# Transformer layer: mixed sparse, gated attention, group-routed experts, normalisation, for 256 tokens

A Trainium2 kernel in Tile, and a series of changes to it. Each change is traced through the code, then its result is given.

Weights stream from HBM through `load_piece` into `raw` tiles, and `split_piece` turns each into an F32R copy `hi` on the scalar engine and a remainder `lo` on the vector engine, so that a projection accumulates three matmuls per k-row in each PSUM tile it fills. `proj_T` takes the pieces of `wt` strictly in order through the counter `nt[0]`, and the host list `chunks` fixes what each index holds. The head loops compute scores, a softmax or its relative, transposes and the value matmuls; `store_y` puts the results into `full`, `finish_group` normalises them, and `split_y` writes their two halves into `hi_t` and `lo_t`, where the split of the input stood before. The output projection, a router, token gathers by matmul against `S`, and the experts follow. Dependences between tile accesses order the engines, and a pool slot passes to the next tile of its tag once every accessor of the earlier tile is done.

## The inputs

The reference program's inputs, by name, type and shape:

~~~text
x: float32 [1, 256, 2048]
w_in: float32 [1, 2048, 5688]
cmp_pos_k: float32 [1, 32, 64]
cmp_w1_k: float32 [1, 32, 64, 64]
cmp_w2_k: float32 [1, 64, 64]
cmp_pos_v: float32 [1, 32, 64]
cmp_w1_v: float32 [1, 32, 64, 64]
cmp_w2_v: float32 [1, 64, 64]
fox_forget_bias: float32 [1, 8]
norm_nsa: float32 [1, 1024]
norm_sb: float32 [1, 512]
norm_fox: float32 [1, 512]
w_out: float32 [1, 2048, 2048]
ln1_g: float32 [1, 2048]
ln1_b: float32 [1, 2048]
router_group_w: float32 [1, 2048, 4]
router_group_b: float32 [1, 4]
router_expert_w: float32 [1, 2048, 16]
router_expert_b: float32 [1, 16]
expert_w_gate: float32 [1, 16, 2048, 256]
expert_w_up: float32 [1, 16, 2048, 256]
expert_w_down: float32 [1, 16, 256, 2048]
ln2_g: float32 [1, 2048]
ln2_b: float32 [1, 2048]
~~~

## The kernel

This version passes the check below. Parts that the changes do not touch are left out, as marked.

~~~python
from contextlib import ExitStack
import numpy as np
import concourse.bacc as bacc
import concourse.bass as bass
import concourse.tile as tile
from concourse import mybir
from concourse._compat import with_exitstack
from concourse.bass_utils import run_bass_kernel_spmd
from concourse.masks import make_identity
F32 = mybir.dt.float32
F32R = mybir.dt.float32r
I32 = mybir.dt.int32
U32 = mybir.dt.uint32
AF = mybir.ActivationFunctionType
ALU = mybir.AluOpType
AX = mybir.AxisListType
PSUM = bass.MemoryType.PSUM
DRAM = bass.MemoryType.DRAM
P = 128
T = 256
D = 2048
KT = D // P
HD = 64
NCMP = 15
NG = 4
EPG = 4
DFF = 256
ALPHA = 2.0 ** 0.25
EPS = 1e-5
FAR = 1e33
NEG = -1e30
SLOPE = [float(np.float32(2.0 ** (-8.0 * i / 16.0))) for i in range(1, 17)]
# ... lines 33 to 37 left out
):
    nc = tc.nc
    V, A, G, PE = nc.vector, nc.scalar, nc.gpsimd, nc.tensor
    cst = ctx.enter_context(tc.tile_pool(name="cst", bufs=1))
    wp = ctx.enter_context(tc.tile_pool(name="wp", bufs=3))
    dram = ctx.enter_context(tc.tile_pool(name="dram", bufs=1, space=DRAM))
# ... lines 44 to 46 left out
    def load_piece(src, shape):
        total = nraw[0] + (3 if rawb else 0)
        pool, bufs = (wp, nraw[0]) if nld[0] % total < nraw[0] else (rawb[0], 3)
        nld[0] += 1
        raw = pool.tile([P, 2048], F32, name="raw", bufs=bufs)
        n = int(np.prod(shape))
        v = raw[:, :n]
        if len(shape) == 2:
            v = v.rearrange("p (a b) -> p a b", a=shape[0])
        nc.sync.dma_start(v, src)
        return raw, n, shape
    def split_piece(raw, n, shape):
        hi = wp.tile([P, 2048], F32R, name="hi")
        lo = wp.tile([P, 2048], F32R, name="lo")
        A.activation(hi[:, :n], raw[:, :n], AF.Copy)
        V.tensor_tensor(lo[:, :n], raw[:, :n], hi[:, :n], op=ALU.subtract)
        r = lambda t: t[:, :n].rearrange("p (a b) -> p a b", a=shape[0])
        return r(hi), r(lo)
    def piece(src, shape):
        return split_piece(*load_piece(src, shape))
    A.preload_act_table_set("natural_log_exp_and_others")
    ident = cst.tile([P, P], F32, name="ident")
    make_identity(nc, ident)
    ones = cst.tile([P, P], F32, name="ones")
    V.memset(ones, 1.0)
    epsc = cst.tile([P, 1], F32, name="epsc")
    V.memset(epsc, EPS)
    big = ctx.enter_context(tc.tile_pool(name="big", bufs=1))
    hi_t = big.tile([P, KT * T], F32R, name="hi_t")
    lo_t = big.tile([P, KT * T], F32R, name="lo_t")
    full = big.tile([P, KT * T], F32, name="full")
    by_k = lambda t: t.rearrange("p (k n) -> p k n", k=KT)
    by_t = lambda t: t.rearrange("p (t n) -> p t n", t=2)
    psp = ctx.enter_context(tc.tile_pool(name="psp", bufs=2, space=PSUM))
    def ps_proj():
        return psp.tile([P, 512], F32, name="pj", bufs=2)
    def ps_s():
        return psp.tile([P, 512], F32, name="s", bufs=3)
    def ps_t():
        return psp.tile([P, 512], F32, name="t", bufs=2)
    def ps_o():
        return psp.tile([P, 512], F32, name="o", bufs=1)
    with tc.tile_pool(name="pa", bufs=1) as pa, \
            ExitStack() as ctxa:
        xh, xl = by_k(hi_t), by_k(lo_t)
        w0 = load_piece(wt[0], (KT, P))
        for q in range(4):
            dst = slice(q * 4, q * 4 + 4)
            raw, n, shape = load_piece(xT[:, dst, :], (4, T))
            rv = raw[:, :n].rearrange("p (a b) -> p a b", a=4)
            A.activation(xh[:, dst, :], rv, AF.Copy)
            V.tensor_tensor(xl[:, dst, :], rv, xh[:, dst, :], op=ALU.subtract)
        nt = [0]
        def proj_T():
            h, l = split_piece(*w0) if nt[0] == 0 else piece(wt[nt[0]], (KT, P))
            nt[0] += 1
            ps = ps_proj()
            o = ps[:, :T]
            for k in range(KT):
                PE.matmul(o, h[:, k, :], xh[:, k, :], start=k == 0, stop=False)
                PE.matmul(o, h[:, k, :], xl[:, k, :], start=False, stop=False)
                PE.matmul(o, l[:, k, :], xh[:, k, :], start=False, stop=k == KT - 1)
            return o
        def proj_N(i, dst):
            pss = [ps_proj(), ps_proj()]
            for kq in range(4):
                h, l = piece(wn[i, kq], (4, 512))
                for k4 in range(4):
                    k = kq * 4 + k4
                    for t in range(2):
                        ts = slice(t * P, t * P + P)
                        PE.matmul(pss[t], xh[:, k, ts], h[:, k4, :], start=k == 0, stop=False)
                        PE.matmul(pss[t], xl[:, k, ts], h[:, k4, :], start=False, stop=False)
                        PE.matmul(pss[t], xh[:, k, ts], l[:, k4, :], start=False, stop=k == KT - 1)
            for t in range(2):
                A.activation(dst[:, t, :], pss[t], AF.Copy)
        pctx = ExitStack()
        pw0 = pctx.enter_context(tc.tile_pool(name="pw0", bufs=1))
        dist = pa.tile([P, 384], F32, name="dist")
        idist = pw0.tile([P, 384], I32, name="idist")
# ... lines 127 to 133 left out
        idc = pw0.tile([P, 2, 16], I32, name="idc")
        G.iota(idc, pattern=[[128, 2], [-16, 16]], base=-31, channel_multiplier=1)
        dc = pa.tile([P, 2, 16], F32, name="dc")
# ... lines 137 to 140 left out
        bc = pa.tile([P, 2, 16, 16], F32, name="bc")
        for gp in range(2):
            for h in range(4):
                for half in range(2):
                    s = gp * 8 + h * 2 + half
                    head = (gp * 2 + half) * 4 + h
                    V.tensor_scalar(bc[:, :, s, :], dc, -SLOPE[head], NEG, op0=ALU.mult, op1=ALU.max)
        rowok = pa.tile([P, 2], F32, name="rowok")
        V.memset(rowok, 1.0)
        G.affine_select(out=rowok, in_=rowok, pattern=[[128, 2]], base=-31, channel_multiplier=1,
                        compare_op=ALU.is_ge, fill=0.0)
        lnc = pw0.tile([P, 2, KT], F32, name="lnc")
        nc.scalar.dma_start(lnc, ln1c)
        rwt = pw0.tile([P, KT, 32], F32, name="rwt")
        nc.scalar.dma_start(rwt, rw)
        rbt = pw0.tile([P, 20], F32, name="rbt")
        nc.scalar.dma_start(rbt, rb.to_broadcast([P, 20]))
        gw = cst.tile([P, KT, 32], F32, name="gw")
        bw = pw0.tile([P, KT, 32], F32, name="bw")
        V.tensor_tensor(gw, rwt, lnc[:, 0, :][:, :, None].to_broadcast([P, KT, 32]), op=ALU.mult)
        V.tensor_tensor(bw, rwt, lnc[:, 1, :][:, :, None].to_broadcast([P, KT, 32]), op=ALU.mult)
        crow = pw0.tile([P, 2, 32], F32, name="crow")
        V.tensor_reduce(crow[:, 0, :], gw.rearrange("p k e -> p e k"), axis=AX.X, op=ALU.add)
        V.tensor_reduce(crow[:, 1, :], bw.rearrange("p k e -> p e k"), axis=AX.X, op=ALU.add)
        cps = ps_t()
        PE.matmul(cps[:, 0:64], ones, crow.rearrange("p a b -> p (a b)"), start=True, stop=True)
        cc = cst.tile([P, 2, 20], F32, name="cc")
        V.tensor_copy(cc[:, 0, :], cps[:, 0:20])
        V.tensor_tensor(cc[:, 1, :], cps[:, 32:52], rbt, op=ALU.add)
        sum4 = cst.tile([P, 32], F32, name="sum4")
        V.tensor_tensor(sum4, ident[:, 0:32], ident[:, 32:64], op=ALU.add)
        V.tensor_tensor(sum4, sum4, ident[:, 64:96], op=ALU.add)
        V.tensor_tensor(sum4, sum4, ident[:, 96:128], op=ALU.add)
        rank = cst.tile([P, 16], F32, name="rank")
        ranki = pw0.tile([P, 16], I32, name="ranki")
        G.iota(ranki, pattern=[[-1, 16]], base=16, channel_multiplier=0)
        G.tensor_copy(rank, ranki)
        ut = cst.tile([P, P], F32, name="ut")
        G.affine_select(out=ut, in_=ones, pattern=[[1, P]], base=0, channel_multiplier=-1,
                        compare_op=ALU.is_gt, fill=0.0)
        sif = cst.tile([P, P], F32, name="sif")
        sii = pw0.tile([P, P], I32, name="sii")
        G.iota(sii, pattern=[[1, P]], base=1, channel_multiplier=0)
        G.tensor_copy(sif, sii)
        info = cst.tile([P, 2, 20], F32, name="info")
        tidi = pw0.tile([P, 2], I32, name="tidi")
# ... lines 187 to 190 left out
        blkm = pa.tile([P, 8], F32, name="blkm")
# ... lines 192 to 196 left out
        w2k = pa.tile([HD, 2, HD], F32, name="w2k")
        w2v = pa.tile([HD, HD], F32, name="w2v")
        KC = pa.tile([P, 2, 2, 16], F32, name="KC")
        V.memset(KC, 0.0)
        VZ = pa.tile([P, 2, 8, HD], F32, name="VZ")
        with tc.tile_pool(name="pq", bufs=1) as pq:
            for kv in range(2):
                w1t = pq.tile([P, 16, HD], F32, name="w1t")
                nc.scalar.dma_start(w1t, w1[kv])
                ks = pq.tile([P, 5, T], F32, name="ks")
                G.memset(ks[:, 4, :], 0.0)
                G.memset(ks[HD:P, 0:4, T - 1:T], 0.0)
                post = pq.tile([P, 16], F32, name="post")
# ... lines 210 to 226 left out
                hb = pq.tile([HD, 1], F32, name="hb")
                V.tensor_copy(hb, hp[0:HD, 60:61])
                hx = pq.tile([HD, 64], F32, name="hx")
# ... lines 230 to 232 left out
                u = pq.tile([HD, 64], F32, name="u")
# ... lines 234 to 239 left out
                V.tensor_scalar(u, u, 1.0, None, op0=ALU.add)
                V.reciprocal(u, u)
                hg = pq.tile([HD, 4, 16], F32, name="hg")
                V.tensor_tensor(hg.rearrange("p g n -> p (g n)"), u, hx, op=ALU.mult)
                if kv == 0:
                    kp = ps_s()
                    PE.matmul(kp[:, 0:64], w2k.rearrange("p a b -> p (a b)"), hg.rearrange("p g n -> p (g n)"),
                              start=True, stop=True)
                    kpv = kp[:, 0:64].rearrange("p (gp hf n) -> p gp hf n", gp=2, hf=2)
                    V.tensor_copy(KC[0:64, :, 0, 0:NCMP], kpv[0:64, :, 0, 0:NCMP])
                    V.tensor_copy(KC[64:128, :, 1, 0:NCMP], kpv[64:128, :, 1, 0:NCMP])
                else:
                    hr = pq.tile([HD, 4, 8, 16], F32, name="hr")
                    V.tensor_copy(hr, hg[:, :, None, :].to_broadcast([HD, 4, 8, 16]))
                    vp = ps_s()
                    for g in range(4):
                        PE.matmul(vp[:, g * HD:(g + 1) * HD], hr[:, g, :, :].rearrange("p a b -> p (a b)"),
                                  w2v, start=True, stop=True)
                    vpv = vp[:, 0:256].rearrange("p (gp hf d) -> p gp hf d", gp=2, hf=2)
                    for gp in range(2):
                        V.tensor_tensor(VZ[:, gp].rearrange("p (h hf) d -> p h hf d", hf=2),
                                        vpv[:, gp][:, None, :, :].to_broadcast([P, 4, 2, HD]),
                                        blkm.rearrange("p (h hf) -> p h hf", hf=2)[:, :, :, None].to_broadcast([P, 4, 2, HD]),
                                        op=ALU.mult)
        pctx = ExitStack()
        wsh, wsl = piece(ws, (KT, 72))
        pq = pctx.enter_context(tc.tile_pool(name="pq2", bufs=1))
        sps = ps_proj()
# ... lines 268 to 272 left out
        sm = pq.tile([P, T], F32, name="sm")
        V.tensor_copy(sm[0:72, :], so)
        gt = pa.tile([P, 2, 48], F32, name="gt")
        gps = ps_t()
        for t in range(2):
            PE.transpose(gps[:, t * 48:t * 48 + 48], sm[0:48, t * P:t * P + P], ident[0:48, 0:48])
        gtf = gt.rearrange("p a b -> p (a b)")
        V.tensor_scalar(gtf, gps[:, 0:96], -1.0, 80.0, op0=ALU.mult, op1=ALU.min)
        A.activation(gtf, gtf, AF.Exp)
        V.tensor_scalar(gtf, gtf, 1.0, None, op0=ALU.add)
        V.reciprocal(gtf, gtf)
        gtv = gt.rearrange("p t (g h j) -> p g t h j", g=4, h=4)
        fb = pa.tile([P, 1], F32, name="fb")
        nc.scalar.dma_start(fb[64:72, :], foxb)
        ff = slice(64, 72)
        lf = pq.tile([P, T], F32, name="lf")
        lx = pq.tile([P, T], F32, name="lx")
        V.tensor_scalar(lx[ff], sm[ff], fb[ff], None, op0=ALU.add)
        A.activation(lf[ff], lx[ff], AF.Abs)
        A.activation(lf[ff], lf[ff], AF.Exp, scale=-1.0)
        A.activation(lf[ff], lf[ff], AF.Ln, bias=1.0)
        V.scalar_tensor_tensor(lf[ff], lx[ff], 0.0, lf[ff], op0=ALU.min, op1=ALU.subtract)
        onesr = pq.tile([P, T], F32, name="onesr")
        V.memset(onesr[ff], 1.0)
        cT = pq.tile([P, T], F32, name="cT")
        V.tensor_tensor_scan(cT[ff], onesr[ff], lf[ff], 0.0, ALU.mult, ALU.add)
        cps = ps_t()
        for t in range(2):
            PE.transpose(cps[:, t * 8:t * 8 + 8], cT[ff, t * P:t * P + P], ident[ff, 64:72])
        cq = pa.tile([P, 2, 8], F32, name="cq")
        V.tensor_copy(cq.rearrange("p a b -> p (a b)"), cps[:, 0:16])
        cd = dram.tile([8, T], F32, name="cd")
        nc.scalar.dma_start(cd, cT[ff])
        pctx.close()
        pw = ctxa.enter_context(tc.tile_pool(name="pw", bufs=2))
        qT = pa.tile([P, 8, T], F32, name="qT")
        pcT = pa.tile([P, 2, T], F32, name="pcT")
        def proj_q(c):
            A.activation(qT[:, c, :], proj_T(), AF.Copy, scale=0.125)
        def compressed(gp):
            scv = ps_s()[:, 0:T].rearrange("p (t s n) -> p t s n", t=2, s=8)
            for h in range(4):
                for t in range(2):
                    PE.matmul(scv[:, t, 2 * h:2 * h + 2, :], qT[:, gp * 4 + h, t * P:t * P + P],
                              KC[:, gp, :, :], start=True, stop=True)
            pc = pw.tile([P, 2, 8, 16], F32, name="pc", bufs=1)
            m16 = pw.tile([P, 2, 8], F32, name="m16", bufs=1)
            s16 = pw.tile([P, 2, 8], F32, name="s16", bufs=1)
            V.tensor_tensor(pc, scv, bc[:, :, gp * 8:gp * 8 + 8, :], op=ALU.add)
            V.tensor_reduce(m16, pc, axis=AX.X, op=ALU.max)
            V.tensor_tensor(pc, pc, m16[:, :, :, None].to_broadcast([P, 2, 8, 16]), op=ALU.subtract)
            A.activation(pc, pc, AF.Exp)
            V.tensor_reduce(s16, pc, axis=AX.X, op=ALU.add)
            V.reciprocal(s16, s16)
            V.tensor_tensor(s16, s16, rowok[:, :, None].to_broadcast([P, 2, 8]), op=ALU.mult)
            sv = s16.rearrange("p t (h hf) -> p hf t h", h=4)
            for half in range(2):
                V.tensor_tensor(sv[:, half], sv[:, half], gtv[:, gp * 2 + half, :, :, 0], op=ALU.mult)
            V.tensor_tensor(pc, pc, s16[:, :, :, None].to_broadcast([P, 2, 8, 16]), op=ALU.mult)
            pcp = ps_t()
            for t in range(2):
                PE.transpose(pcp[:, t * P:t * P + P], pc[:, t].rearrange("p s n -> p (s n)"), ident)
            V.tensor_copy(pcT[:, gp, :], pcp[:, 0:T])
        for c in range(4):
            proj_q(c)
        compressed(0)
        SKW = pa.tile([P, 2, 2, 2, T], F32, name="SKW")
        G.memset(SKW[0:64, :, 1, :, :], 0.0)
        G.memset(SKW[64:128, :, 0, :, :], 0.0)
        for br in range(2):
            for gp in range(2):
                o = proj_T()
                A.activation(SKW[0:64, gp, 0, br, :], o[0:64, :], AF.Copy)
                A.activation(SKW[64:128, gp, 1, br, :], o[64:128, :], AF.Copy)
        SVW = pw.tile([P, 2, 512], F32, name="VV")
        proj_N(0, SVW)
        gain = pa.tile([P, KT], F32, name="gain")
        nc.scalar.dma_start(gain, gains)
        yT, yTh, yTl = by_k(full), by_k(hi_t), by_k(lo_t)
        def store_y(c, o, ssq, first):
            A.activation(yT[:, c, :], o, AF.Copy)
            if first:
                A.activation(ssq, o, AF.Square)
            else:
                sq = pw.tile([P, T], F32, name="sq")
                A.activation(sq, o, AF.Square)
                G.tensor_tensor(ssq, ssq, sq, op=ALU.add)
        def finish_group(c0, c1, ssq):
            ps = ps_t()
            PE.matmul(ps[:, :T], ones, ssq, start=True, stop=True)
            rs = pw.tile([P, T], F32, name="rs", bufs=1)
            A.activation(rs, ps[:, :T], AF.Ln, bias=epsc, scale=1.0 / ((c1 - c0) * P))
            A.activation(rs, rs, AF.Exp, scale=-0.5)
            for c in range(c0, c1):
                V.scalar_tensor_tensor(yT[:, c, :], yT[:, c, :], gain[:, c:c + 1], rs, op0=ALU.mult, op1=ALU.mult)
        def split_y(c0, c1):
            for c in range(c0, c1):
                A.activation(yTh[:, c, :], yT[:, c, :], AF.Copy)
                V.tensor_tensor(yTl[:, c, :], yT[:, c, :], yTh[:, c, :], op=ALU.subtract)
        def transposes(blocks, k):
            tp = ps_t()
            for j, b in enumerate(blocks):
                PE.transpose(tp[:, j * P:j * P + P], b, ident)
            pt = pw.tile([P, 384], F32, name="pt", bufs=4)
            if k % 2 == 0:
                A.activation(pt, tp[:, 0:384], AF.Copy)
            else:
                V.tensor_copy(pt, tp[:, 0:384])
            return pt
        ssq = pw.tile([P, T], F32, name="ssq")
        for c in range(8):
            gp, h = c // 4, c % 4
            if c == 4:
                compressed(1)
            s0 = ps_s()
            PE.matmul(s0, qT[:, c, 0:P], SKW[:, gp, :, :, 0:P], start=True, stop=True)
            s1 = [ps_s(), ps_s()]
            for half in range(2):
                PE.matmul(s1[half], qT[:, c, P:T], SKW[:, gp, half, :, :], start=True, stop=True)
            mx = pw.tile([P, 2, 2, 2], F32, name="mx")
            sm8 = pw.tile([P, 2, 2, 2], F32, name="sm8")
            prs = []
            for half in range(2):
                head = (gp * 2 + half) * 4 + h
                bias = pw.tile([P, 384], F32, name="bias")
                G.tensor_scalar(bias, dist, -SLOPE[head], None, op0=ALU.mult)
                pr = pw.tile([P, 2, 384], F32, name="bg", bufs=5)
                prs.append(pr)
                for t in range(2):
                    ks_ = slice(0, 128) if t == 0 else slice(128, 384)
                    for br in range(2):
                        sin = s0[:, (half * 2 + br) * P:(half * 2 + br + 1) * P] if t == 0 else \
                            s1[half][:, br * T:(br + 1) * T]
                        V.tensor_tensor_reduce(pr[:, br, ks_], sin, bias[:, ks_], -1.0, 3e38, ALU.add, ALU.min,
                                               mx[:, half, t, br:br + 1])
                        A.activation(pr[:, br, ks_], pr[:, br, ks_], AF.Exp, bias=mx[:, half, t, br:br + 1],
                                     scale=-1.0, accum_out=sm8[:, half, t, br:br + 1])
            V.reciprocal(sm8, sm8)
            V.tensor_tensor(sm8, sm8, gtv[:, gp * 2:gp * 2 + 2, :, h, 1:3], op=ALU.mult)
            o = ps_o()[:, :T]
            for half in range(2):
                g = gp * 2 + half
                pr = prs[half]
                for t in range(2):
                    ks_ = slice(0, 128) if t == 0 else slice(128, 384)
                    w = 128 if t == 0 else 256
                    V.tensor_tensor(pr[:, :, ks_], pr[:, :, ks_],
                                    sm8[:, half, t, :][:, :, None].to_broadcast([P, 2, w]), op=ALU.mult)
                oh = o[half * 64:half * 64 + 64, :]
                for br in range(2):
                    pt = transposes([pr[:, br, j * P:j * P + P] for j in range(3)], br)
                    vc = slice(br * T + g * HD, br * T + g * HD + HD)
                    PE.matmul(oh, SVW[:, 0, vc], pt[:, 0:T], start=br == 0, stop=False)
                    PE.matmul(oh[:, P:T], SVW[:, 1, vc], pt[:, T:T + P], start=False, stop=False)
                PE.matmul(oh, VZ[:, gp, h * 2 + half, :], pcT[:, gp, :], start=False, stop=True)
            store_y(c, o, ssq, c == 0)
            if c < 4:
                proj_q(c + 4)
        finish_group(0, 8, ssq)
        KBs = []
        for i in range(2):
            kb = pa.tile([P, 2, T], F32, name=f"KB{i}")
# ... lines 435 to 438 left out
        def pair_scores():
            kb = KBs[npair[0] % 2]
            npair[0] += 1
            o = proj_T()
            A.activation(kb[0:64, 0, :], o[0:64, :], AF.Copy)
            A.activation(kb[64:128, 1, :], o[64:128, :], AF.Copy)
            o = proj_T()
            qb = pw.tile([P, T], F32, name="qb")
            A.activation(qb, o, AF.Copy, scale=0.125)
            s0, s1 = ps_s(), ps_s()
            PE.matmul(s0[:, 0:T], qb[:, 0:P], kb[:, :, 0:P], start=True, stop=True)
            PE.matmul(s1, qb[:, P:T], kb, start=True, stop=True)
            return s0[:, 0:T], s1
        def pair_pv(blocks, vt, p, c, ssq, first):
            o = ps_o()[:, :T]
            for half in range(2):
                oh = o[half * 64:half * 64 + 64, :]
                pt = transposes(blocks[half], half)
                vc = slice((2 * p + half) * HD, (2 * p + half + 1) * HD)
                PE.matmul(oh, vt[:, 0, vc], pt[:, 0:T], start=True, stop=False)
                PE.matmul(oh[:, P:T], vt[:, 1, vc], pt[:, T:T + P], start=False, stop=True)
            store_y(c, o, ssq, first)
        seg = pa.tile([P, 768], F32, name="seg")
# ... lines 462 to 464 left out
        SBV = pw.tile([P, 2, 512], F32, name="VV")
        proj_N(1, SBV)
        ssq = pw.tile([P, T], F32, name="ssq")
        for p in range(4):
            s0, s1 = pair_scores()
            e = pw.tile([P, 768], F32, name="bg", bufs=5)
# ... lines 471 to 474 left out
            sp = pw.tile([P, 768], F32, name="bg", bufs=5)
# ... lines 476 to 485 left out
            for dd in (d0, d1):
                G.affine_select(out=dd(e), in_=dd(e), pattern=[[0, 2], [-1, P]], base=0, channel_multiplier=1,
                                compare_op=ALU.is_gt, fill=NEG)
            A.activation(e, e, AF.Exp)
            blocks = [[e[:, half * P:half * P + P], e[:, 256 + half * T:256 + half * T + P],
                       e[:, 256 + half * T + P:256 + half * T + T]] for half in range(2)]
            pair_pv(blocks, SBV, p, 8 + p, ssq, p == 0)
        finish_group(8, 12, ssq)
        FV = pw.tile([P, 2, 512], F32, name="VV")
        proj_N(2, FV)
        ssq = pw.tile([P, T], F32, name="ssq")
        for p in range(4):
            cb = pw.tile([P, 2, T], F32, name="cb")
            nc.scalar.dma_start(cb, cd[2 * p:2 * p + 2, :][None, :, :].to_broadcast([P, 2, T]))
            fbias = pw.tile([P, 2, 384], F32, name="bg", bufs=5)
            for half in range(2):
                hd = 2 * p + half
                for t in range(2):
                    w = P * (t + 1)
                    G.tensor_scalar(fbias[:, half, t * P:t * P + w], cb[:, half, 0:w], -1.0, cq[:, t, hd:hd + 1],
                                    op0=ALU.mult, op1=ALU.add)
            for sl in (slice(0, P), slice(T, T + P)):
                G.affine_select(out=fbias[:, :, sl], in_=fbias[:, :, sl], pattern=[[0, 2], [-1, P]], base=0,
                                channel_multiplier=1, compare_op=ALU.is_ge, fill=NEG)
            s0, s1 = pair_scores()
            if p == 3:
                split_y(0, 12)
            mx = pw.tile([P, 2, 2], F32, name="fmx")
            sm4 = pw.tile([P, 2, 2], F32, name="fsm")
            pr = pw.tile([P, 2, 384], F32, name="bg", bufs=5)
            for half in range(2):
                for t in range(2):
                    ks_ = slice(0, 128) if t == 0 else slice(128, 384)
                    sin = s0[:, half * P:half * P + P] if t == 0 else s1[:, half * T:half * T + T]
                    V.tensor_tensor_reduce(pr[:, half, ks_], sin, fbias[:, half, ks_], -1.0, 3e38, ALU.add, ALU.min,
                                           mx[:, half, t:t + 1])
                    A.activation(pr[:, half, ks_], pr[:, half, ks_], AF.Exp, bias=mx[:, half, t:t + 1],
                                 scale=-1.0, accum_out=sm4[:, half, t:t + 1])
            V.reciprocal(sm4, sm4)
            for t in range(2):
                ks_ = slice(0, 128) if t == 0 else slice(128, 384)
                w = 128 if t == 0 else 256
                V.tensor_tensor(pr[:, :, ks_], pr[:, :, ks_], sm4[:, :, t:t + 1].to_broadcast([P, 2, w]), op=ALU.mult)
            blocks = [[pr[:, half, j * P:j * P + P] for j in range(3)] for half in range(2)]
            pair_pv(blocks, FV, p, 12 + p, ssq, p == 0)
        finish_group(12, 16, ssq)
        split_y(12, 16)
    x1d = dram.tile([T, D], F32, name="x1d")
    rt = ctx.enter_context(tc.tile_pool(name="rt", bufs=1))
    sidx = rt.tile([P, 5], U32, name="sidx")
    gidx = rt.tile([P, 5], U32, name="gidx")
    gsl = rt.tile([P, 5, 20], F32, name="gsl")
    flagi = rt.tile([P, 1], I32, name="flagi")
    govi = rt.tile([P, 1], I32, name="govi")
    xgp = ctx.enter_context(tc.tile_pool(name="xgp", bufs=1))
    xgh = xgp.tile([P, KT, T], F32R, name="xgh")
    xgl = xgp.tile([P, KT, T], F32R, name="xgl")
    lng = xgp.tile([P, D], F32, name="lng")
    lnb = xgp.tile([P, D], F32, name="lnb")
    S = xgp.tile([P, 2, 4, P], F32R, name="S")
    nld[0] = 0
    rawb.append(ctx.enter_context(tc.tile_pool(name="rawb", bufs=3)))
    def norm_rows(src):
        for i, t_ in enumerate((lng, lnb)):
            nc.scalar.dma_start(t_[0:1, :], src[i:i + 1, :])
            G.partition_broadcast(t_, t_[0:1, :], channels=P)
    x1h, x1l = by_t(hi_t), by_t(lo_t)
    def gather(pair):
        for k in range(0, KT, 2):
            for src, dst, e in ((x1h, xgh, 0), (x1l, xgl, 1)):
                ps = (ps_proj if e == 0 else ps_t)()
                for j in range(2):
                    for t in range(2):
                        m = PE.matmul(ps[:, j * T:j * T + T], src[:, t, (k + j) * P:(k + j + 1) * P],
                                      S[:, t, 2 * pair:2 * pair + 2, :], start=t == 0, stop=t == 1)
                        tc.keep_in_program_order(m)
                d = dst[:, k:k + 2, :].rearrange("p a b -> p (a b)")
                if e == 0:
                    A.activation(d, ps, AF.Copy)
                else:
                    V.tensor_copy(d, ps)
    with tc.tile_pool(name="pb", bufs=1) as pb, \
            tc.tile_pool(name="pb2", bufs=2) as pb2:
# ... lines 569 to 571 left out
        bst = pb.tile([P, 2, 4, 6], F32, name="bst")
        lgp = [ps_s(), ps_o()]
        for c in range(4):
            mm = [ps_proj() if c % 2 == 0 else ps_s() for _ in range(2)]
            for kq in range(4):
                h, l = piece(wo[c, kq], (4, 512))
                for k4 in range(4):
                    k = kq * 4 + k4
                    for t in range(2):
                        ts = slice(t * P, t * P + P)
                        PE.matmul(mm[t], yTh[:, k, ts], h[:, k4, :], start=k == 0, stop=False)
                        PE.matmul(mm[t], yTl[:, k, ts], h[:, k4, :], start=False, stop=False)
                        PE.matmul(mm[t], yTh[:, k, ts], l[:, k4, :], start=False, stop=k == KT - 1)
            cs = slice(c * 512, c * 512 + 512)
            for t in range(2):
# ... lines 587 to 591 left out
                vT = pb2.tile([P, 4, P], F32, name="vT")
# ... lines 593 to 596 left out
        lg = pb2.tile([P, T], F32, name="vT")
# ... lines 598 to 602 left out
        mv = pb.tile([P, 2, 2], F32, name="mv")
        for t in range(2):
            V.bn_aggr(mv[:, t, :], bst[:, t, :, :])
        rstd = pb.tile([P, 2], F32, name="rstd")
        A.activation(rstd, mv[:, :, 1], AF.Ln, bias=epsc)
        A.activation(rstd, rstd, AF.Exp, scale=-0.5)
        nmr = pb.tile([P, 2], F32, name="nmr")
        V.scalar_tensor_tensor(nmr, mv[:, :, 0], -1.0, rstd, op0=ALU.mult, op1=ALU.mult)
        L = pb.tile([P, 2, 20], F32, name="L")
# ... lines 612 to 617 left out
        def b3(ap, n):
            return ap[:, :, None].to_broadcast([P, 2, n])
        def first_max(src, n, name):
            m = pb.tile([P, 2], F32, name=name + "m")
            V.tensor_reduce(m, src, axis=AX.X, op=ALU.max)
            eq = pb.tile([P, 2, n], F32, name=name + "e")
            V.tensor_tensor(eq, src, b3(m, n), op=ALU.is_equal)
            V.tensor_tensor(eq, eq, rank[:, None, 0:n].to_broadcast([P, 2, n]), op=ALU.mult)
            r = pb.tile([P, 2], F32, name=name + "r")
            V.tensor_reduce(r, eq, axis=AX.X, op=ALU.max)
            V.tensor_tensor(eq, eq, b3(r, n), op=ALU.is_equal)
            return m, eq
        gm, og = first_max(lgr, 4, "g")
        eg = pb.tile([P, 2, 4], F32, name="eg")
        V.tensor_tensor(eg, lgr, b3(gm, 4), op=ALU.subtract)
        A.activation(eg, eg, AF.Exp)
        gwt = pb.tile([P, 2], F32, name="gwt")
        V.tensor_reduce(gwt, eg, axis=AX.X, op=ALU.add)
        V.reciprocal(gwt, gwt)
        pen = pb.tile([P, 2, 4], F32, name="pen")
        V.tensor_scalar(pen, og, 1.0, 1e30, op0=ALU.subtract, op1=ALU.mult)
        le = pb.tile([P, 2, 16], F32, name="le")
# ... lines 640 to 644 left out
        dd = pb.tile([P, 2], F32, name="dd")
        V.tensor_tensor(dd, m2, m1, op=ALU.subtract)
        A.activation(dd, dd, AF.Exp)
        wa = pb.tile([P, 2], F32, name="wa")
# ... lines 649 to 661 left out
        pm = pb.tile([P, 2, 4], F32, name="pm")
# ... lines 663 to 667 left out
        po = pb.tile([P, 2], F32, name="po")
        V.tensor_reduce(po, pm, axis=AX.X, op=ALU.max)
        V.tensor_scalar(po, po, -128.0, None, op0=ALU.add)
        SO = pb2.tile([P, 2, P], F32, name="vT")
        for t in range(2):
            V.tensor_scalar(SO[:, t, :], sif, po[:, t:t + 1], None, op0=ALU.is_equal)
        cn = pb.tile([P, 4], F32, name="cn")
        V.tensor_scalar(cn, pp[:, 8:12], 128.0, None, op0=ALU.is_gt)
        fl = pb.tile([P, 2], F32, name="fl")
# ... lines 677 to 689 left out
        ti = pb.tile([P, 5], F32, name="ti")
        V.tensor_scalar(ti, gsl[:, :, 16], -1.0, 0.0, op0=ALU.add, op1=ALU.max)
        V.tensor_copy(gidx, ti)
        tz = pb.tile([P, 5], F32, name="tz")
# ... lines 694 to 708 left out
    with tc.tile_pool(name="pm", bufs=1) as pm_, \
            tc.tile_pool(name="pm2", bufs=2) as pm2:
        norm_rows(ln2r)
        nhalf = pm_.tile([P, 1], F32, name="nhalf")
        V.memset(nhalf, -0.5)
        def gate_up(xh_, xl_, sl, srcs, gate):
# ... lines 715 to 722 left out
            hs = pm2.tile([P, DFF], F32, name="hs")
# ... lines 724 to 728 left out
            hh = pm2.tile([P, 2, P], F32R, name="hh")
            hl = pm2.tile([P, 2, P], F32R, name="hl")
# ... lines 731 to 734 left out
        def down(hh, hl, srcs, dps, first, last):
            for half in range(2):
                h, l = piece(srcs[half], (2, 1024))
                for c2 in range(2):
                    o = dps[half * 2 + c2]
                    cs = slice(c2 * 512, c2 * 512 + 512)
                    for k in range(2):
                        PE.matmul(o, hh[:, k, :], h[:, k, cs], start=first and k == 0, stop=False)
                        PE.matmul(o, hl[:, k, :], h[:, k, cs], start=False, stop=False)
                        PE.matmul(o, hh[:, k, :], l[:, k, cs], start=False, stop=last and k == 1)
        def down_psum():
            return [ps_s(), ps_s(), ps_s(), ps_o()]
        def second_norm(dps, xr, gi):
            st = pm2.tile([P, 4, 6], F32, name="st")
# ... lines 749 to 752 left out
            mv2 = pm2.tile([P, 2], F32, name="mv2")
            V.bn_aggr(mv2, st)
            V.tensor_scalar(mv2[:, 1:2], mv2[:, 1:2], EPS, None, op0=ALU.add)
            rs2 = pm2.tile([P, 2], F32, name="rs2")
# ... lines 757 to 765 left out
        def rows(gi):
            xr = by_t(full)[:, gi % 2, :]
            G.indirect_dma_start(out=xr, out_offset=None, in_=x1d,
                                 in_offset=bass.IndirectOffsetOnAxis(ap=gidx[:, gi:gi + 1], axis=0))
            return xr
        def run_expert(i):
            g, e = divmod(i, EPG)
            return gate_up(xgh, xgl, slice(g % 2 * P, g % 2 * P + P), [egu[i, kq] for kq in range(4)],
                           gsl[:, g, i:i + 1])
# ... lines 775 to 789 left out
        with tc.If(flag > 0):
# ... lines 791 to 797 left out
            go = pm2.tile([P, EPG], F32, name="go")
# ... lines 799 to 802 left out
            for e in range(EPG):
                cur = gate_up(xgh, xgl, slice(0, P),
                              [egv[bass.ds(gov, 1), e, kq].rearrange("o p (a b) -> p (o a) b", a=4) for kq in range(4)],
                              go[:, e:e + 1])
                down(*cur, [edv[bass.ds(gov, 1), e, hf].rearrange("o p (a b) -> p (o a) b", a=2) for hf in range(2)],
                     dps, e == 0, e == EPG - 1)
            second_norm(dps, xr, 4)
def kernel(x, w_in, cmp_pos_k, cmp_w1_k, cmp_w2_k, cmp_pos_v, cmp_w1_v, cmp_w2_v, fox_forget_bias,
# ... lines 811 to 815 left out
    def heads_first(t):
        return t.reshape((2, 2, 4, HD) + t.shape[1:]).swapaxes(1, 2).reshape(t.shape)
    def swap_cols(t):
        return heads_first(t.T).T
    nq = swap_cols(w[:, 0:1024])
    ck, cv, sk, sv, wk, wv = (w[:, 1024 + 256 * i:1280 + 256 * i] for i in range(6))
    ng = w[:, 2560:2608]
    sbq, sbk, sbv, fq, fk, fv = (w[:, 2608 + 512 * i:3120 + 512 * i] for i in range(6))
    ffw = w[:, 5680:5688]
    def tpieces(m):
        n = m.shape[1] // P
        return [m[:, i * P:(i + 1) * P].reshape(KT, P, P).transpose(1, 0, 2) for i in range(n)]
    nqp = tpieces(nq)
    chunks = tpieces(ck) + tpieces(cv) + nqp[:4] + tpieces(sk) + tpieces(wk) + nqp[4:]
    for q_, k_ in ((sbq, sbk), (fq, fk)):
        for kc, qc in zip(tpieces(k_), tpieces(q_)):
            chunks += [kc, qc]
    wt = c(np.stack(chunks))
    wn = c(np.stack([m.reshape(4, 4, P, 512).transpose(0, 2, 1, 3)
                     for m in (np.concatenate([sv, wv], 1), sbv, fv)]))
    wsm = np.concatenate([ng, np.zeros((D, 16), w.dtype), ffw], 1).reshape(KT, P, 72).transpose(1, 0, 2)
    pos = np.stack([a(t)[0].reshape(16, 2, HD).transpose(1, 2, 0).reshape(P, 16) for t in (cmp_pos_k, cmp_pos_v)])
# ... lines 838 to 850 left out
    edn = a(expert_w_down)[0].reshape(16, 2, P, 2, 1024).transpose(0, 3, 2, 1, 4)
    xT = x.T.reshape(KT, P, T).transpose(1, 0, 2)
    names = ["x", "xT", "wt", "wn", "ws", "pos", "w1", "w2", "foxb", "gains", "wo",
             "ln1c", "ln1r", "rw", "rb", "egu", "edn", "ln2r"]
# ... lines 855 to 857 left out
    aps = [nc.dram_tensor(k, v.shape, mybir.dt.from_np(v.dtype), kind="ExternalInput").ap() for k, v in feeds.items()]
    o = nc.dram_tensor("out_0_dram", (T, D), F32, kind="ExternalOutput").ap()
# ... lines 860 to 864 left out
~~~

## The check

Each version is built for the chip and then run in the instruction-level simulator with its race detector on. The run must end, and the outputs must be finite and agree with the reference within bounds. A version can fail by a data race (a PSUM bank conflict among them), a semaphore race, a deadlock, NaN or inf, wrong values, a read of memory that it has not written, or a refusal by the build. The simulator fills memory that was never written with NaN and refuses most reads of bytes that still belong to an earlier tile. Tile gives a tile its slot at its first write; tiles of one tag take their slots in the order in which the code first writes them, while other ready work may be reordered; a deadlock over slots is found when the kernel is built.

## Change 1, to the kernel above

~~~diff
--- before.py
+++ after.py
@@ -98,7 +98,7 @@
             V.tensor_tensor(xl[:, dst, :], rv, xh[:, dst, :], op=ALU.subtract)
         nt = [0]
         def proj_T():
-            h, l = split_piece(*w0) if nt[0] == 0 else piece(wt[nt[0]], (KT, P))
+            h, l = piece(wt[nt[0]], (KT, P))
             nt[0] += 1
             ps = ps_proj()
             o = ps[:, :T]
@@ -261,6 +261,14 @@
                                         vpv[:, gp][:, None, :, :].to_broadcast([P, 4, 2, HD]),
                                         blkm.rearrange("p (h hf) -> p h hf", hf=2)[:, :, :, None].to_broadcast([P, 4, 2, HD]),
                                         op=ALU.mult)
+        SKW = pa.tile([P, 2, 2, 2, T], F32, name="SKW")
+        G.memset(SKW[0:64, :, 1, :, :], 0.0)
+        G.memset(SKW[64:128, :, 0, :, :], 0.0)
+        for br in range(2):
+            for gp in range(2):
+                o = proj_T()
+                A.activation(SKW[0:64, gp, 0, br, :], o[0:64, :], AF.Copy)
+                A.activation(SKW[64:128, gp, 1, br, :], o[64:128, :], AF.Copy)
         pctx = ExitStack()
         wsh, wsl = piece(ws, (KT, 72))
         pq = pctx.enter_context(tc.tile_pool(name="pq2", bufs=1))
@@ -305,47 +313,42 @@
         nc.scalar.dma_start(cd, cT[ff])
         pctx.close()
         pw = ctxa.enter_context(tc.tile_pool(name="pw", bufs=2))
-        qT = pa.tile([P, 8, T], F32, name="qT")
-        pcT = pa.tile([P, 2, T], F32, name="pcT")
-        def proj_q(c):
-            A.activation(qT[:, c, :], proj_T(), AF.Copy, scale=0.125)
-        def compressed(gp):
-            scv = ps_s()[:, 0:T].rearrange("p (t s n) -> p t s n", t=2, s=8)
-            for h in range(4):
-                for t in range(2):
-                    PE.matmul(scv[:, t, 2 * h:2 * h + 2, :], qT[:, gp * 4 + h, t * P:t * P + P],
-                              KC[:, gp, :, :], start=True, stop=True)
-            pc = pw.tile([P, 2, 8, 16], F32, name="pc", bufs=1)
-            m16 = pw.tile([P, 2, 8], F32, name="m16", bufs=1)
-            s16 = pw.tile([P, 2, 8], F32, name="s16", bufs=1)
-            V.tensor_tensor(pc, scv, bc[:, :, gp * 8:gp * 8 + 8, :], op=ALU.add)
-            V.tensor_reduce(m16, pc, axis=AX.X, op=ALU.max)
-            V.tensor_tensor(pc, pc, m16[:, :, :, None].to_broadcast([P, 2, 8, 16]), op=ALU.subtract)
-            A.activation(pc, pc, AF.Exp)
-            V.tensor_reduce(s16, pc, axis=AX.X, op=ALU.add)
-            V.reciprocal(s16, s16)
-            V.tensor_tensor(s16, s16, rowok[:, :, None].to_broadcast([P, 2, 8]), op=ALU.mult)
-            sv = s16.rearrange("p t (h hf) -> p hf t h", h=4)
-            for half in range(2):
-                V.tensor_tensor(sv[:, half], sv[:, half], gtv[:, gp * 2 + half, :, :, 0], op=ALU.mult)
-            V.tensor_tensor(pc, pc, s16[:, :, :, None].to_broadcast([P, 2, 8, 16]), op=ALU.mult)
-            pcp = ps_t()
-            for t in range(2):
-                PE.transpose(pcp[:, t * P:t * P + P], pc[:, t].rearrange("p s n -> p (s n)"), ident)
-            V.tensor_copy(pcT[:, gp, :], pcp[:, 0:T])
-        for c in range(4):
-            proj_q(c)
-        compressed(0)
-        SKW = pa.tile([P, 2, 2, 2, T], F32, name="SKW")
-        G.memset(SKW[0:64, :, 1, :, :], 0.0)
-        G.memset(SKW[64:128, :, 0, :, :], 0.0)
-        for br in range(2):
-            for gp in range(2):
-                o = proj_T()
-                A.activation(SKW[0:64, gp, 0, br, :], o[0:64, :], AF.Copy)
-                A.activation(SKW[64:128, gp, 1, br, :], o[64:128, :], AF.Copy)
         SVW = pw.tile([P, 2, 512], F32, name="VV")
         proj_N(0, SVW)
+        qT = pa.tile([P, 8, T], F32, name="qT")
+        for c in range(8):
+            o = proj_T()
+            A.activation(qT[:, c, :], o, AF.Copy, scale=0.125)
+        scp = ps_s()
+        scv = scp.rearrange("p (t s n) -> p t s n", t=2, s=16)
+        for c in range(8):
+            for t in range(2):
+                PE.matmul(scv[:, t, 2 * c:2 * c + 2, :], qT[:, c, t * P:t * P + P],
+                          KC[:, c // 4, :, :], start=True, stop=True)
+        pc = pa.tile([P, 2, 16, 16], F32, name="pc")
+        m32 = pw.tile([P, 2, 16], F32, name="m32", bufs=1)
+        s32 = pw.tile([P, 2, 16], F32, name="s32", bufs=1)
+        V.tensor_tensor(pc, scv, bc, op=ALU.add)
+        V.tensor_reduce(m32, pc, axis=AX.X, op=ALU.max)
+        V.tensor_tensor(pc, pc, m32[:, :, :, None].to_broadcast([P, 2, 16, 16]), op=ALU.subtract)
+        A.activation(pc, pc, AF.Exp)
+        V.tensor_reduce(s32, pc, axis=AX.X, op=ALU.add)
+        V.reciprocal(s32, s32)
+        V.tensor_tensor(s32, s32, rowok[:, :, None].to_broadcast([P, 2, 16]), op=ALU.mult)
+        for gp in range(2):
+            for half in range(2):
+                V.tensor_tensor(
+                    s32.rearrange("p t (gp h hf) -> p gp hf t h", gp=2, h=4)[:, gp, half],
+                    s32.rearrange("p t (gp h hf) -> p gp hf t h", gp=2, h=4)[:, gp, half],
+                    gtv[:, gp * 2 + half, :, :, 0], op=ALU.mult)
+        V.tensor_tensor(pc, pc, s32[:, :, :, None].to_broadcast([P, 2, 16, 16]), op=ALU.mult)
+        pcT = pa.tile([P, 2, T], F32, name="pcT")
+        pcp = ps_t()
+        for gp in range(2):
+            for t in range(2):
+                PE.transpose(pcp[:, (gp * 2 + t) * P:(gp * 2 + t + 1) * P],
+                             pc[:, t, gp * 8:gp * 8 + 8, :].rearrange("p s n -> p (s n)"), ident)
+        V.tensor_copy(pcT.rearrange("p a b -> p (a b)"), pcp)
         gain = pa.tile([P, KT], F32, name="gain")
         nc.scalar.dma_start(gain, gains)
         yT, yTh, yTl = by_k(full), by_k(hi_t), by_k(lo_t)
@@ -382,8 +385,6 @@
         ssq = pw.tile([P, T], F32, name="ssq")
         for c in range(8):
             gp, h = c // 4, c % 4
-            if c == 4:
-                compressed(1)
             s0 = ps_s()
             PE.matmul(s0, qT[:, c, 0:P], SKW[:, gp, :, :, 0:P], start=True, stop=True)
             s1 = [ps_s(), ps_s()]
@@ -426,8 +427,6 @@
                     PE.matmul(oh[:, P:T], SVW[:, 1, vc], pt[:, T:T + P], start=False, stop=False)
                 PE.matmul(oh, VZ[:, gp, h * 2 + half, :], pcT[:, gp, :], start=False, stop=True)
             store_y(c, o, ssq, c == 0)
-            if c < 4:
-                proj_q(c + 4)
         finish_group(0, 8, ssq)
         KBs = []
         for i in range(2):
@@ -825,8 +824,7 @@
     def tpieces(m):
         n = m.shape[1] // P
         return [m[:, i * P:(i + 1) * P].reshape(KT, P, P).transpose(1, 0, 2) for i in range(n)]
-    nqp = tpieces(nq)
-    chunks = tpieces(ck) + tpieces(cv) + nqp[:4] + tpieces(sk) + tpieces(wk) + nqp[4:]
+    chunks = tpieces(ck) + tpieces(cv) + tpieces(sk) + tpieces(wk) + tpieces(nq)
     for q_, k_ in ((sbq, sbk), (fq, fk)):
         for kc, qc in zip(tpieces(k_), tpieces(q_)):
             chunks += [kc, qc]
~~~

The change moves the SKW and SVW projections ahead of all eight query projections, merges the two `compressed` passes into one over sixteen head slots, reorders `chunks` on the host, and has `proj_T` load piece 0 itself. Two things are to be checked: whether the order of `chunks` matches the order of the `proj_T` calls, and whether `scv`, `bc`, `s32` and `pcT` agree on the head-slot layout.

Each `proj_T` call takes `wt[nt[0]]` and adds one. The four pieces of `ck` and `cv` still head `chunks`, and neither they nor the calls that take them change, so the moved `SKW` loop starts at index 4. Its calls, `br` outer and `gp` inner, take 4 to 7, now two `sk` and two `wk` pieces. The `qT` loop takes 8 to 15, query pieces 0 to 7, and `pair_scores` still starts at 16. `piece` loads index 0 itself; `w0` merely goes unread.

`bc` numbers its slots `gp * 8 + h * 2 + half`. With `c` equal to `gp * 4 + h`, `2 * c:2 * c + 2` names the same two slots, and `(gp h hf)` splits `s32` alike. `scv` is 2 × 16 × 16 = 512 fp32, one bank. Its sixteen matmuls write disjoint columns and none accumulates; the Trainium skill (PSUM — Partial Sum Buffer) says that a group's first matmul clears written bits, not data.

The transpose of slots `gp * 8:gp * 8 + 8` lands at `(gp * 2 + t) * P`, which is `pcT[:, gp, :]` at `t * P`. All four layouts agree.

Verdict: it passes the check.

Result: the version passed the check.

## Change 2, on top of change 1

~~~diff
--- before.py
+++ after.py
@@ -89,11 +89,10 @@
     with tc.tile_pool(name="pa", bufs=1) as pa, \
             ExitStack() as ctxa:
         xh, xl = by_k(hi_t), by_k(lo_t)
-        w0 = load_piece(wt[0], (KT, P))
-        for q in range(4):
-            dst = slice(q * 4, q * 4 + 4)
-            raw, n, shape = load_piece(xT[:, dst, :], (4, T))
-            rv = raw[:, :n].rearrange("p (a b) -> p a b", a=4)
+        for half in range(2):
+            raw, n, shape = load_piece(xT[:, half * 8:half * 8 + 8, :], (8, T))
+            dst = slice(half * 8, half * 8 + 8)
+            rv = raw.rearrange("p (a b) -> p a b", a=8)
             A.activation(xh[:, dst, :], rv, AF.Copy)
             V.tensor_tensor(xl[:, dst, :], rv, xh[:, dst, :], op=ALU.subtract)
         nt = [0]
~~~

The change drops the early load `w0` and brings `xT` in as two pieces of eight k-rows each instead of four pieces of four. Two things are to be checked: whether the two pieces fill every row of `xh` and `xl` from exactly the columns of `raw` that were loaded, and whether each `raw` slot handed out by `load_piece` has been read by its last reader before it is rewritten.

`KT` is 16 and `T` is 256. A load of shape `(8, T)` gives `n` = 2048, the full width of `raw`, so `raw.rearrange("p (a b) -> p a b", a=8)` covers exactly the columns that were loaded. `half` 0 and 1 give rows 0 to 7 and 8 to 15, the same rows in `xT` and in `dst`. For each, the activation writes `xh[:, dst, :]` from `rv`, and the subtraction writes `xl[:, dst, :]` from `rv` and that `xh`. All sixteen rows of both are filled once.

Before `rawb.append`, `total` equals `nraw[0]`, so every load takes a `raw` of `wp`. Each of the two tiles has two readers, the activation and the subtraction, and its slot passes on only after both. Neither reader needs a later load, so a load that waits for the slot is served.

In the version it starts from, `proj_T` calls `piece(wt[nt[0]], (KT, P))`, so `w0` had no reader to lose. Three fewer loads change no pool choice here, and `nld[0] = 0` restarts the count before `rawb` joins.

Verdict: it passes the check.

Result: the version passed the check.

## Change 3, on top of change 2

~~~diff
--- before.py
+++ after.py
@@ -823,7 +823,8 @@
     def tpieces(m):
         n = m.shape[1] // P
         return [m[:, i * P:(i + 1) * P].reshape(KT, P, P).transpose(1, 0, 2) for i in range(n)]
-    chunks = tpieces(ck) + tpieces(cv) + tpieces(sk) + tpieces(wk) + tpieces(nq)
+    nqp = tpieces(nq)
+    chunks = tpieces(ck) + tpieces(cv) + nqp[:4] + tpieces(sk) + tpieces(wk) + nqp[4:]
     for q_, k_ in ((sbq, sbk), (fq, fk)):
         for kc, qc in zip(tpieces(k_), tpieces(q_)):
             chunks += [kc, qc]
~~~

The change reorders the host-side list `chunks`, placing the first four query pieces before the `sk` and `wk` pieces and the other four after them, and leaves the device code alone. Two things are to be checked: whether the four `proj_T` calls that fill `SKW` receive the `sk` and `wk` pieces, and whether each `qT[:, c, :]` receives query piece `c`.

Each `proj_T` call takes `wt[nt[0]]` and adds one, and the device code keeps the order of the version it starts from: the `SKW` loop, then eight `qT` calls, then `pair_scores`. In that version the `sk` and `wk` pieces stand at 4 to 7, behind two pieces each of `ck` and `cv`, and the `SKW` loop takes those indices. The new list puts `nqp[:4]` at 4 to 7. Every piece has the same shape, so no load objects: `SKW` with `br` 0 is filled from query pieces 0 and 1, and with `br` 1 from query pieces 2 and 3.

The `qT` loop takes 8 to 15. The list holds `sk` at 8 and 9, `wk` at 10 and 11, and `nqp[4:]` at 12 to 15. So `qT[:, 0:4, :]` holds key projections scaled by 0.125, while `qT[:, 4:8, :]` is right. From 16 on the list is unchanged.

For `c` below 4, keys therefore act as queries, against `KC` as well as against `SKW`. For `c` from 4 up, right queries meet query projections in place of keys. All of these values are written and finite, but the attention rows of all eight chunks are wrong.

Verdict: it gives wrong values.

Result: the version gave wrong values.

~~~text
output 0 (1, 256, 2048): relative error 3.666e-01 (under 2e-2 is asked for); farthest at (0, 31, 1154): 435.20404052734375 for -57.47731018066406
~~~

## Change 4, on top of change 2

~~~diff
--- before.py
+++ after.py
@@ -506,8 +506,6 @@
                 G.affine_select(out=fbias[:, :, sl], in_=fbias[:, :, sl], pattern=[[0, 2], [-1, P]], base=0,
                                 channel_multiplier=1, compare_op=ALU.is_ge, fill=NEG)
             s0, s1 = pair_scores()
-            if p == 3:
-                split_y(0, 12)
             mx = pw.tile([P, 2, 2], F32, name="fmx")
             sm4 = pw.tile([P, 2, 2], F32, name="fsm")
             pr = pw.tile([P, 2, 384], F32, name="bg", bufs=5)
@@ -527,7 +525,6 @@
             blocks = [[pr[:, half, j * P:j * P + P] for j in range(3)] for half in range(2)]
             pair_pv(blocks, FV, p, 12 + p, ssq, p == 0)
         finish_group(12, 16, ssq)
-        split_y(12, 16)
     x1d = dram.tile([T, D], F32, name="x1d")
     rt = ctx.enter_context(tc.tile_pool(name="rt", bufs=1))
     sidx = rt.tile([P, 5], U32, name="sidx")
@@ -541,7 +538,6 @@
     lng = xgp.tile([P, D], F32, name="lng")
     lnb = xgp.tile([P, D], F32, name="lnb")
     S = xgp.tile([P, 2, 4, P], F32R, name="S")
-    nld[0] = 0
     rawb.append(ctx.enter_context(tc.tile_pool(name="rawb", bufs=3)))
     def norm_rows(src):
         for i, t_ in enumerate((lng, lnb)):
~~~

The change removes both calls of `split_y` and the statement that sets `nld[0]` back to zero before `rawb` is appended. Two things are to be checked: whether `load_piece` picks a valid pool and a free `raw` slot from whatever count `nld[0]` has reached, and whether `yTh` and `yTl` hold the split of `yT` when the `wo` matmuls read them.

`load_piece` computes `nld[0] % total`, and once `rawb` is appended `total` is `nraw[0] + 3`. Any starting count gives a remainder below `total`, which selects either `wp` with `nraw[0]` slots or `rawb[0]` with 3. A `raw` slot passes on only after the two readers in `split_piece`, whichever remainder comes first. Without the reset only the phase of the rotation shifts, and each load still gets a valid slot.

`yTh` and `yTl` are `by_k(hi_t)` and `by_k(lo_t)`, the same views as `xh` and `xl`. The attention results go elsewhere: `store_y` and `finish_group` write `yT`, a view of `full`. Only `split_y` carries `yT` into `yTh` and `yTl`, for rows 0 to 11 and then 12 to 15, and both calls are gone.

The `wo` matmuls then read `yTh[:, k, ts]` and `yTl[:, k, ts]` for all sixteen `k`, and find the split of the input `xT` that the loop at the top stored there. The memory is written and finite, so nothing stops the run. The output projection multiplies `wo` by the input rather than by the attention result.

Verdict: it gives wrong values.

Result: the version gave wrong values.

~~~text
output 0 (1, 256, 2048): relative error 1.390e+00 (under 2e-2 is asked for); farthest at (0, 59, 1686): 602.9869995117188 for -606.8338623046875
~~~

## Change 5, to the kernel above

~~~diff
--- before.py
+++ after.py
@@ -98,7 +98,7 @@
             V.tensor_tensor(xl[:, dst, :], rv, xh[:, dst, :], op=ALU.subtract)
         nt = [0]
         def proj_T():
-            h, l = split_piece(*w0) if nt[0] == 0 else piece(wt[nt[0]], (KT, P))
+            h, l = piece(wt[nt[0]], (KT, P))
             nt[0] += 1
             ps = ps_proj()
             o = ps[:, :T]
@@ -426,8 +426,6 @@
                     PE.matmul(oh[:, P:T], SVW[:, 1, vc], pt[:, T:T + P], start=False, stop=False)
                 PE.matmul(oh, VZ[:, gp, h * 2 + half, :], pcT[:, gp, :], start=False, stop=True)
             store_y(c, o, ssq, c == 0)
-            if c < 4:
-                proj_q(c + 4)
         finish_group(0, 8, ssq)
         KBs = []
         for i in range(2):
~~~

The change makes `proj_T` load piece 0 through `piece` instead of splitting `w0`, and removes the `proj_q(c + 4)` call from the head loop. Two things are to be checked: whether `pair_scores` receives the `wt` pieces meant for it as `nt[0]` advances, and whether `qT[:, 4:8, :]` is written before `compressed(1)` and the score matmuls read it.

`chunks` holds four pieces of `ck` and `cv`, then `nqp[:4]` at 4 to 7, `sk` and `wk` at 8 to 11, `nqp[4:]` at 12 to 15, and the pairs from 16. The four `proj_q` calls before `compressed(0)` and the four `SKW` calls bring `nt[0]` to 12. With `proj_q(c + 4)` gone from the head loop, the first `pair_scores` takes 12 and 13, query pieces 4 and 5, as its key and query. This shift by four is a fault, but one that only the final comparison would show.

`qT` has eight chunks. `proj_q` is its only writer, and the remaining calls come from `for c in range(4):`, which fill `qT[:, 0:4, :]`. No line writes `qT[:, 4:8, :]`.

Iterations `c` 0 to 3 read only written chunks. At `c == 4` the loop calls `compressed(1)`, whose first matmul takes `qT[:, gp * 4 + h, t * P:t * P + P]` with `gp` 1 and `h` 0, that is `qT[:, 4, 0:P]`. The `s0` matmul of the same iteration reads that chunk too. The read of unwritten SBUF stops the run before any output is compared.

Verdict: it reads memory that it has not written, or goes out of bounds.

Result: the version read memory that it had not written, or went out of bounds.

~~~text
RuntimeError: Attempt to read data for sbuf tensor qT_620 (id: 81) accessed memory that's uninitialized
~~~
